# A change to a kernel

A Trainium2 kernel in raw Bass. Each change is traced through the code before it is run; then its result is given, and at the end why.

## The inputs

From the reference program:

~~~python
D_MODEL = 1024
BATCH = 1
SEQ = 1024
DEPTH = 2
CHUNK = 64
Q_BLOCK = 128
HEAD_DIM = 64
EPS = 1e-5
NEG = -1e30
A_HEADS = 4
A_V_DIM = 2 * HEAD_DIM
B_HEADS = 4
B_KV_HEADS = 2
B_GROUP = B_HEADS // B_KV_HEADS
B_WINDOW = 128
B_WIN_CHUNKS = B_WINDOW // CHUNK
C_HEADS = 4
N_ALIBI = A_HEADS + B_HEADS
D_MIX = A_HEADS * A_V_DIM + B_HEADS * HEAD_DIM + C_HEADS * HEAD_DIM
D_FF = 4 * D_MODEL
SPLIT_SIZES = (
    A_HEADS * 2 * HEAD_DIM,
    A_HEADS * 2 * HEAD_DIM,
    A_HEADS * A_V_DIM,
    B_HEADS * HEAD_DIM,
    B_KV_HEADS * HEAD_DIM,
    B_KV_HEADS * HEAD_DIM,
    C_HEADS * HEAD_DIM,
    C_HEADS * HEAD_DIM,
    C_HEADS * HEAD_DIM,
    C_HEADS,
)
D_IN = sum(SPLIT_SIZES)
kernel_name = "hybrid_diff_swa_sink_fox_block"
_drawn_inputs = setup_inputs
def setup_inputs(seed: int = 0) -> dict:
    key = jax.random.key(seed)
    ks = jax.random.split(key, 13)
    nrm = jax.random.normal
    f32 = jnp.float32
    x = nrm(ks[0], (BATCH, SEQ, D_MODEL), f32)
    w_in = nrm(ks[1], (DEPTH, D_MODEL, D_IN), f32) * D_MODEL ** -0.5
    a_lambda = 0.1 * nrm(ks[2], (DEPTH, 4, HEAD_DIM), f32)
    a_subln = 1.0 + 0.02 * nrm(ks[3], (DEPTH, A_V_DIM), f32)
    b_sinks = 0.5 * nrm(ks[4], (DEPTH, B_HEADS), f32)
    c_fbias = 3.0 + 0.5 * nrm(ks[5], (DEPTH, C_HEADS), f32)
    w_out = nrm(ks[6], (DEPTH, D_MIX, D_MODEL), f32) * D_MIX ** -0.5
    g_mix = 1.0 + 0.02 * nrm(ks[7], (DEPTH, D_MODEL), f32)
    g_mlp = 1.0 + 0.02 * nrm(ks[8], (DEPTH, D_MODEL), f32)
    w_up = nrm(ks[9], (DEPTH, D_MODEL, D_FF), f32) * D_MODEL ** -0.5
    w_down = nrm(ks[10], (DEPTH, D_FF, D_MODEL), f32) * D_FF ** -0.5
    g_final = 1.0 + 0.02 * nrm(ks[11], (D_MODEL,), f32)
    return {"x": x, "w_in": w_in, "a_lambda": a_lambda, "a_subln": a_subln, "b_sinks": b_sinks,
            "c_fbias": c_fbias, "w_out": w_out, "g_mix": g_mix, "g_mlp": g_mlp,
            "w_up": w_up, "w_down": w_down, "g_final": g_final}
def setup_inputs(seed=0):
    import zlib
    import numpy as np
    out = dict(_drawn_inputs(seed))
    spreads = {}
    factors = {'a_subln': 4.618, 'b_sinks': 37.517, 'g_final': 23.147, 'c_fbias': 22.976, 'g_mlp': 4.792}
    for name, (base, spread) in spreads.items():
        noise = np.random.default_rng([zlib.crc32(name.encode()), seed]).standard_normal(out[name].shape)
        drawn = base * np.exp(spread * noise) if base else spread * noise
        out[name] = __import__('jax').numpy.asarray(drawn.astype(out[name].dtype))
    for name, factor in factors.items():
        out[name] = (out[name] * factor).astype(out[name].dtype)
    return out
~~~

## The kernel

This version passes the check below. Parts that the changes do not touch are left out, as marked.

~~~python
import math
from contextlib import ExitStack
import numpy as np
import concourse.bass as bass
from concourse import mybir
F32 = mybir.dt.float32
F32R = mybir.dt.float32r
ALU = mybir.AluOpType
ACT = mybir.ActivationFunctionType
AX = mybir.AxisListType
P = 128
BANK = 512
KB = 1024
class Half:
    def __init__(self, index, step, units, slab=None, side=0):
        self.index, self.step, self.units, self.slab, self.side = index, step, units, slab, side
        self.blocks = sum(n for _, _, n in units)
        self.last = False
# ... lines 19 to 22 left out
        self.step, self.first, self.half = step, first, half
        self.values = None
        self.pieces, self.ends, self.ended, self.split = [], None, None, []
        self.turns_v = None
# ... lines 27 to 30 left out
def hybrid_encoder(nc, x, w_in, a_lambda, a_subln, b_sinks, c_fbias, w_out, g_mix, g_mlp,
                   w_up, w_down, g_final, out):
    _, S, D = x.shape
    DEPTH = w_in.shape[0]
    HD = a_lambda.shape[2]
# ... lines 36 to 40 left out
    NC = D // P
    NQ = S // P
# ... lines 43 to 46 left out
    OFF_BQ = OFF_AV + AH * 2 * HD
# ... lines 48 to 56 left out
    ORDER = [("B", 0), ("B", 1), ("C", 0), ("C", 1), ("A", 0), ("A", 1), ("A", 2), ("A", 3)]
    PAIRS = len(ORDER)
    FIRST_A = 4
# ... lines 60 to 63 left out
    Q, K, V_ = 0, 1, 2
    SLABS = [None, (0, Q), (0, K), (0, V_), (1, Q), (2, K), (2, Q), (2, V_)]
# ... lines 66 to 77 stand in the diff
    EVACS = IN + NPARTIAL + 8 + GROUPS * 2 * NC
    FFN_LOAD, FFN_DONE, FFN_EVAC = IN + 9, IN + 8, IN + NPARTIAL + 8
    NSPLIT = IN - 1
    NTURNS = sum(1 for s in SLABS if s and s[1] == V_)
    def slab_of(p, kind):
        return SLABS.index((0 if ORDER[p][0] == "B" and kind != Q else p, kind))
# ... lines 84 to 89 left out
    NT = PAIRS * NQ
# ... lines 91 to 93 left out
        return i + 1 - blocks, blocks
    def phases(t):
# ... lines 96 to 106 stand in the diff
        halves.append(Half(len(halves), step, units, slab, side))
        return halves[-1]
    for t in range(NT + 1):
        mine = []
        if t:
            grp, b = ORDER[(t - 1) // NQ][0], window(t - 1)[1]
            if grp == "A":
                mine = [add_half(t - 1, [(0, at, min(4, b - at))]) for at in range(0, b, 4)]
            elif 2 * b <= 4:
                mine = [add_half(t - 1, [(0, 0, b), (1, 0, b)])]
            else:
                mine = [add_half(t - 1, [(j, at, min(4, b - at))]) for j in range(2) for at in range(0, b, 4)]
            mine[-1].last = True
        for slab in MIX_AT.get(t, []):
            mine += [add_half(None, [(0, 4 * side, 4)], slab, side) for side in range(2)]
        for k, half in enumerate(mine or [None]):
# ... lines 123 to 128 left out
    for h in halves:
        if h.slab is None:
            h.used = used
            used += 1
            same = [o.used + 1 for o in halves[:h.index] if o.slab is None and (o.index - h.index) % 2 == 0]
            h.frees = same[-1] if same else 0
# ... lines 135 to 185 stand in the diff
        for j in range(2):
            at = (j + 2 if len(now) >= 4 else j) if wide else 0
            now[min(at, len(now) - 1)].exps.append(j)
        now[1 if wide and len(now) >= 4 else 0].second = wide
    def load_done(n):
        return n if n < EXTRA else n - 1
# ... lines 192 to 196 left out
    with ExitStack() as ctx:
        def sem(name):
            return ctx.enter_context(nc.semaphore(name))
        base = (nc.sbuf_base + 31) // 32 * 32
        def place(name, shape, offset, dtype=F32):
            return nc.alloc_sbuf_tensor_at(name, shape, dtype, offset=base + offset)
        W_AT, REGION_AT, PT_AT = 0, (20 * KB, 84 * KB), 148 * KB
        TMP_AT, RMS_AT, GATE_AT, X_AT, T_AT = 156 * KB, 160 * KB, 164 * KB, 168 * KB, 200 * KB
# ... lines 205 to 215 left out
        first_rows = place("first_rows", [P, NQ, D], REGION_AT[1])
# ... lines 217 to 223 left out
        causal_raw = place("causal_raw", [P, P], PT_AT)
        lam_raw = place("lam_raw", [P, DEPTH * 4 * HD], PT_AT + 4 * KB)
        lam_prod_place = place("lam_prod", [P, DEPTH * 2 * HD], PT_AT + 6 * KB)
        sq_sum = place("sq_sum", [P, S], TMP_AT)
        part = place("part", [P, S], TMP_AT)
# ... lines 229 to 236 stand in the diff
        def small(name, shape, dtype=F32):
            t = place(name, shape, cursor[0], dtype)
            cursor[0] += (4 * int(np.prod(shape[1:])) + 31) // 32 * 32
            assert base + cursor[0] <= nc.sbuf_usable_end
            return t
        ident = small("ident", [P, P])
        ident_r = small("ident_r", [P, P], F32R)
        ones = small("ones", [P, 1])
        far = small("far", [P, S])
        near = small("near", [P, 2 * P])
        causal = small("causal", [P, P], F32R)
        NPAR = (2 * DEPTH + 1) * NC
        param = small("param", [P, 64])
        mix_gain = small("mix_gain", [P, DEPTH * NC])
        q_scale = small("q_scale", [P, PAIRS])
# ... lines 252 to 258 left out
        rms_col = small("rms_col", [P, NQ])
# ... lines 260 to 263 left out
        row_sum = small("row_sum", [P, 8])
        sink_exp = small("sink_exp", [P, 8])
        inv_sum = small("inv_sum", [P, 8])
        lam_ratio = small("lam_ratio", [P, 8])
        a_sum = small("a_sum", [P, AH * NQ])
        o_sq = small("o_sq", [P, AH * NQ])
        o_inv = small("o_inv", [P, AH * NQ])
        wait_slot = small("wait_slot", [P, 1])
        par_raw = place("par_raw", [64, P], TMP_AT)
        ps = [ctx.enter_context(nc.psum_tensor(f"ps{i}", [P, 2 * BANK], F32)) for i in range(4)]
        w_loaded = sem("w_loaded")
        w_hi_done = sem("w_hi_done")
        w_split = sem("w_split")
        slab_done = sem("slab_done")
# ... lines 278 to 313 left out
        o_summed = sem("o_summed")
        o_normed = sem("o_normed")
        o_squared = sem("o_squared")
# ... lines 317 to 322 left out
        setup_pool = sem("setup_pool")
        setup_dve = sem("setup_dve")
        setup_act = sem("setup_act")
        setup_pe = sem("setup_pe")
# ... lines 327 to 332 left out
        def w_slot(l, done):
            return (DONE * l + done) % 2
# ... lines 335 to 339 left out
        def _(sp):
# ... lines 341 to 358 left out
            for l in range(DEPTH):
                win = w_dram(w_in, l)
                def load_proj(s):
                    if s == 0:
                        return load(l, s, halves_of(win[:, :, D_IN - P:D_IN]))
                    p, kind = SLABS[s]
                    grp, n = ORDER[p]
                    if grp == "B" and kind == Q:
                        at = OFF_BQ + HD * n
# ... lines 368 to 373 left out
                if l == 0:
                    sp.dma_start(lam_raw[:], a_lambda.rearrange("(o l) k d -> o (l k d)", o=1).to_broadcast([P, DEPTH * 4 * HD])).then_inc(bc_loaded, 16)
                    sp.dma_start(sink_raw[:], b_sinks.rearrange("(o l) h -> o (l h)", o=1).to_broadcast([P, DEPTH * BH])).then_inc(bc_loaded, 16)
# ... lines 377 to 382 left out
                def load_out(k):
                    load(l, OUT + k if k < 4 else OUT + k + 1, halves_of(wo[:, :, k * P:(k + 1) * P]))
# ... lines 385 to 387 left out
                for k in range(3):
                    load_out(k)
                for c in range(LATE):
                    restore(c)
                load_out(3)
# ... lines 393 to 403 stand in the diff
                    with sp.Fori(0, NC // 2) as m:
                        for j in range(2):
# ... lines 406 to 412 left out
                sp.dma_start(out_rows[:, :, i * w:(i + 1) * w], rows[:, :, i * w:(i + 1) * w]).then_inc(out_done, 16)
            sp.wait_ge(out_done, 4 * 16)
        @block.gpsimd
        def _(pool):
            pool.memset(par_raw[:], 0.0).then_inc(setup_pool, 1)
            pool.memset(ident[:], 0.0).then_inc(setup_pool, 1)
            pool.memset(causal_raw[:], 0.0).then_inc(setup_pool, 1)
            pool.iota(far[:], [[-1, S]], base=S - P, channel_multiplier=1,
                      allow_small_or_imprecise_dtypes=True).then_inc(setup_pool, 1)
            pool.iota(near[:], [[-1, 2 * P]], base=P, channel_multiplier=1,
                      allow_small_or_imprecise_dtypes=True).then_inc(setup_pool, 1)
            pool.wait_ge(setup_pool, 5)
            pool.affine_select(out=ident[:], in_=ident[:], compare_op=ALU.not_equal, fill=1.0, base=0,
                               pattern=[[-1, P]], channel_multiplier=1).then_inc(setup_pool, 1)
            pool.affine_select(out=causal_raw[:], in_=causal_raw[:], compare_op=ALU.is_ge, fill=NEG, base=0,
                               pattern=[[-1, P]], channel_multiplier=1).then_inc(setup_pool, 1)
            def norm_squares(n):
                for k in range(NC):
                    pool.wait_ge(squared, NC * n + k + 1)
                    if k == 0:
                        if n:
                            pool.wait_ge(ss_done, n)
                        nc.gpsimd.tensor_tensor(sq_sum[:], ring[0][:], ones[:, 0:1].to_broadcast([P, S]),
                                                ALU.mult).then_inc(sq_added, 1)
                    else:
                        pool.wait_ge(sq_added, NC * n + k)
                        nc.gpsimd.tensor_tensor(sq_sum[:], sq_sum[:], ring[k % 2][:], ALU.add).then_inc(sq_added, 1)
# ... lines 440 to 446 stand in the diff
                    o = o_out[:, FIRST_A + n].rearrange("p (b e) -> p b e", e=P)
                    nc.gpsimd.tensor_tensor(o, o, o_inv[:, n * NQ:(n + 1) * NQ].unsqueeze(2).to_broadcast([P, NQ, P]),
                                            ALU.mult).then_inc(o_scaled, 1)
                for n in range(2, IN):
# ... lines 451 to 453 left out
                for n in range(OUT, OUT + 3):
                    low_weights(n)
                scale_head(2)
                low_weights(OUT + 3)
                pool.wait_ge(w_hi_done, LOADS * l + EXTRA + 1)
# ... lines 459 to 464 stand in the diff
        def _(act):
            A = nc.scalar
            def split_load(l, n):
                act.wait_ge(w_loaded, 32 * LOADS * l + 32 * n + 32)
                if n == EXTRA:
                    A.activation(xw_hi[:].rearrange("p i k n -> p (i k) n"), w_raw[:, 0:2 * NPARTIAL],
                                 ACT.Copy).then_inc(w_hi_done, 1)
                    return
                d = load_done(n)
                if DONE * l + d > 1:
                    act.wait_ge(slab_done, DONE * l + d - 1)
                A.activation(w_hi[:, w_slot(l, d)], w_raw[:], ACT.Copy).then_inc(w_hi_done, 1)
            def prepare(n, k, c, h_hi, gain, square=True):
                if square:
                    if NC * n + k >= 2:
                        act.wait_ge(sq_added, NC * n + k - 1)
                    A.activation(ring[k % 2][:], xt[:, c], ACT.Square).then_inc(squared, 1)
# ... lines 482 to 510 left out
            for l in range(DEPTH):
                here, there = l % 2, (l + 1) % 2
                q_hi, k_hi, v_parts, probs = q_his[there], k_his[there], v_partss[there], probss[there]
                def part_high(s):
                    p, kind = SLABS[s]
                    if kind == V_:
                        act.wait_ge(v_turned, NTURNS * l + sum(1 for z in SLABS[1:s + 1] if z[1] == V_))
                        A.activation(v_parts[:, kv_slot(p), :, 0], ps[1][:].rearrange("p (b d) -> p b d", d=P),
                                     ACT.Copy).then_inc(part_hi, 1)
                        return
                    act.wait_ge(evacuated, EVACS * l + s + 1)
                    dst = q_hi[:, q_slot(p)] if kind == Q else k_hi[:, kv_slot(p)]
                    A.activation(dst, part[:], ACT.Copy).then_inc(part_hi, 1)
# ... lines 524 to 547 left out
                def exponentials(t, j):
                    p, i = t // NQ, t % NQ
                    grp, n = ORDER[p]
                    width, at = window(t)[1] * P, (2 * t + j) % 8
                    act.wait_ge(max_done, NT * l + t + 1)
                    total = a_sum[:, n * NQ + i:n * NQ + i + 1] if grp == "A" and j == 0 else row_sum[:, at:at + 1]
# ... lines 554 to 560 left out
                def half_high(half):
                    act.wait_ge(turned, NHALF * l + half.index + 1)
                    bank = bank_of(l, half)
                    src = ps[2][:, BANK * bank:BANK * bank + half.blocks * P]
                    if half.slab is not None:
                        c = chunk_of(half.slab)
                        A.activation(wide_hi[here][:, half.slab, at_slab(half)], src, ACT.Copy,
                                     scale=mix_gain[:, NC * l + c:NC * l + c + 1]).then_inc(pt_hi_done, 1)
                        return
                    if NUSED * l + half.frees:
                        act.wait_ge(pt_used, NUSED * l + half.frees)
                    A.activation(pt_hi[:, bank, 0:half.blocks], src.rearrange("p (b q) -> p b q", q=P),
                                 ACT.Copy).then_inc(pt_hi_done, 1)
                def finish_o(t):
                    p, i = t // NQ, t % NQ
                    grp, n = ORDER[p]
                    act.wait_ge(o_summed, NT * l + t + 1)
# ... lines 578 to 584 stand in the diff
                    for j in range(2):
                        at = i * P + (HD * n if grp == "B" else HD * j)
                        o = o_out[:, j if grp == "B" else p, at:at + HD]
                        e = A.activation(o, o, ACT.Copy, scale=inv_sum[:, (2 * t + j) % 8:(2 * t + j) % 8 + 1])
                    e.then_inc(o_normed, 1)
                def rms_of_heads(n0, n1):
# ... lines 591 to 611 stand in the diff
                    half_high(half)
                h_hi = wide_hi[there]
# ... lines 614 to 620 stand in the diff
                u_hi = wide_hi[here]
                def next_weights(k, j):
                    act.wait_ge(w_loaded, 32 * (LOADS * l + FFN_LOAD + 2) + 32 * k + 32)
                    act.wait_ge(slab_done, DONE * l + FFN_DONE + 1 + k)
                    A.activation(w_hi[:, w_slot(l, FFN_DONE + j)], w_raw[:], ACT.Copy).then_inc(w_hi_done, 1)
# ... lines 626 to 666 left out
        def _(dve):
# ... lines 668 to 676 left out
            dve.wait_ge(setup_pool, 5)
# ... lines 678 to 682 left out
            V.memset(near[:, 0:CHUNK], NEG)
            V.memset(near[CHUNK:P, CHUNK:P], NEG)
            dve.wait_ge(setup_pe, 1)
            V.tensor_copy(param[:], ps[1][:, 0:64])
            dve.wait_ge(setup_pool, 7)
            V.tensor_copy(ident_r[:], ident[:])
            V.tensor_copy(causal[:], causal_raw[:])
            V.drain()
            def split_load(l, n):
                dve.wait_ge(w_hi_done, LOADS * l + n + 1)
                j = w_slot(l, load_done(n))
                V.tensor_tensor(w_lo[:, j], w_raw[:], w_hi[:, j].bitcast(F32), ALU.subtract).then_inc(w_split, 1)
# ... lines 695 to 698 left out
            def invert_rms(n):
                dve.wait_ge(rms_done, n + 1)
                V.reciprocal(rms_col[:], rms_col[:]).then_inc(rms_inverted, 1)
            for c in range(NC):
                dve.wait_ge(x_turned, c + 1)
                V.tensor_copy(xt[:, c], ps[2 + c % 2][:]).then_inc(x_ready, 1)
# ... lines 705 to 709 left out
            for l in range(DEPTH):
# ... lines 711 to 713 left out
                def evacuate(s):
# ... lines 715 to 717 left out
                    p, kind = SLABS[s]
                    src = ps[s % 2 if s < 4 else 1]
# ... lines 720 to 725 left out
                def part_low(s):
                    p, kind = SLABS[s]
                    dve.wait_ge(part_hi, NSPLIT * l + s)
                    if kind == V_:
                        e = V.tensor_tensor(v_parts[:, kv_slot(p), :, 1], ps[1][:].rearrange("p (b d) -> p b d", d=P),
                                            v_parts[:, kv_slot(p), :, 0].bitcast(F32), ALU.subtract)
                    elif kind == Q:
                        e = V.tensor_tensor(q_lo[:, q_slot(p)], part[:], q_hi[:, q_slot(p)].bitcast(F32), ALU.subtract)
                    else:
                        e = V.tensor_tensor(k_lo[:, kv_slot(p)], part[:], k_hi[:, kv_slot(p)].bitcast(F32), ALU.subtract)
                    e.then_inc(split_done, 1)
# ... lines 737 to 855 left out
                def sum_values(t):
# ... lines 857 to 868 left out
                    else:
                        dst = o_out[:, p, i * P:(i + 1) * P].rearrange("p (m e) -> p m e", e=HD)
# ... lines 871 to 882 left out
                def add_out(k):
                    dve.wait_ge(x_back[k], 16 * (l + 1))
                    dve.wait_ge(slab_done, DONE * l + OUT + k + 1)
                    V.tensor_tensor(xt[:, k], ps[1][:], xt[:, k], ALU.add).then_inc(evacuated, 1)
                dve.wait_ge(x_spilled, 16 * NC * (l + 1))
                for s in slots:
# ... lines 889 to 893 left out
                    if s.first and t:
                        if ORDER[(t - 1) // NQ][0] == "A":
                            combine(t - 1)
                        else:
# ... lines 898 to 904 stand in the diff
                            evacuate(s.ends)
                        else:
# ... lines 907 to 912 stand in the diff
                        lambdas()
                    if t in SCALE_AT and s.first:
# ... lines 915 to 921 stand in the diff
                V.drain()
                o = o_out[:, PAIRS - 1].rearrange("p (b e) -> p b e", e=P)
                V.tensor_tensor(o, o, o_inv[:, 3 * NQ:4 * NQ].unsqueeze(2).to_broadcast([P, NQ, P]),
# ... lines 925 to 929 left out
                for f, c in enumerate(OFIN):
                    dve.wait_ge(x_back[c], 16 * (l + 1))
                    if c < NPARTIAL:
                        lasts += 1
                        dve.wait_ge(last_done, NPARTIAL * l + lasts)
                    else:
# ... lines 936 to 942 stand in the diff
                u_hi, u_lo = wide_hi[here], wide_lo[here]
                def next_weights(k, j):
                    dve.wait_ge(w_hi_done, LOADS * l + FFN_LOAD + 3 + k)
                    z = w_slot(l, FFN_DONE + j)
                    V.tensor_tensor(w_lo[:, z], w_raw[:], w_hi[:, z].bitcast(F32), ALU.subtract).then_inc(w_split, 1)
                def hidden(g, m, j):
                    dve.wait_ge(slab_done, DONE * l + FFN_DONE + 16 * g + 2 * m + (j + 1))
# ... lines 950 to 969 left out
                for k in range(NC):
                    dve.wait_ge(slab_done, DONE * l + FFN_DONE + 16 * (GROUPS - 1) + NC + k + 1)
                    V.tensor_tensor(xt[:, k], ps[k % 2][:], xt[:, k], ALU.add).then_inc(evacuated, 1)
# ... lines 973 to 980 left out
            for c in range(NC):
                dve.wait_ge(y_turned, c + 1)
                V.tensor_tensor(rows[:, :, c * P:(c + 1) * P], ps[FINAL_PS[c % 3]][:].rearrange("p (b d) -> p b d", d=P),
                                rms_col[:].unsqueeze(2).to_broadcast([P, NQ, P]), ALU.mult).then_inc(rows_done, 1)
        @block.tensor
        def _(pe):
            T = nc.tensor
            def turn(src, dst, count, done):
                for b in range(count):
                    tr = T.transpose(dst[:, b * P:(b + 1) * P], src[:, b * P:(b + 1) * P], ident[:])
                tr.then_inc(done, 1)
            def sum_squares(n):
                pe.wait_ge(sq_added, NC * n + NC)
                for b in range(NQ):
                    mm = T.matmul(ps[2][:, b:b + 1], sq_sum[:, b * P:(b + 1) * P], ones[:], start=True, stop=True)
                mm.then_inc(ss_done, 1)
            def spread_rms(n):
                pe.wait_ge(rms_inverted, n + 1)
                for b in range(NQ):
                    mm = T.matmul(ps[2][:, b * P:(b + 1) * P], rms_col[:, b:b + 1].to_broadcast([P, P]), ident[:],
                                  start=True, stop=True)
                mm.then_inc(rms_spread, 1)
            def accumulate(p, w0, w1, h0, h1, start, stop):
                for n, (w, h) in enumerate(((w0, h0), (w0, h1), (w1, h0))):
                    for t in range(S // BANK):
                        mm = T.matmul(ps[p][:, bass.ts(t, BANK)], w, h[:, bass.ts(t, BANK)],
                                      start=(start and n == 0), stop=(stop and n == 2))
                return mm
            pe.wait_ge(setup_pool, 6)
            pe.wait_ge(par_loaded, 16 * (2 * DEPTH + 3))
            T.transpose(ps[1][:, 0:64], par_raw[:], ident[0:64, 0:64]).then_inc(setup_pe, 1)
            def turn_x(c):
                if c % 2 == 0:
                    pe.wait_ge(x_loaded[c // 2], 16)
                if c >= 2:
                    pe.wait_ge(x_ready, c - 1)
                for b in range(NQ):
                    tr = T.transpose(ps[2 + c % 2][:, b * P:(b + 1) * P], first_rows[:, b, c * P:(c + 1) * P], ident[:])
                tr.then_inc(x_turned, 1)
            for l in range(DEPTH):
                here, there = l % 2, (l + 1) % 2
                h_hi, h_lo = wide_hi[here], wide_lo[here]
                q_hi, q_lo, k_hi, k_lo = q_his[there], q_los[there], k_his[there], k_los[there]
                v_parts, probs = v_partss[there], probss[there]
                def piece(s, c, p):
                    j = w_slot(l, s)
                    mm = accumulate(p, w_hi[:, j, c], w_lo[:, j, c], h_hi[:, c], h_lo[:, c], c == 0, c == NC - 1)
                    if c == NC - 1:
                        mm.then_inc(slab_done, 1)
                def project(s):
                    pe.wait_ge(w_split, LOADS * l + s + 1)
# ... lines 1032 to 1085 left out
                def dense(pieces):
                    for s, c in pieces:
# ... lines 1088 to 1105 left out
                        mm = accumulate(1, w_hi[:, j, chunk_of(c)], w_lo[:, j, chunk_of(c)], wide_hi[here][:, c],
                                        wide_lo[here][:, c], c == 0, c == LATE - 1)
                        if c == LATE - 1:
                            mm.then_inc(slab_done, 1)
                def turn_half(half):
# ... lines 1111 to 1113 left out
                    if half.slab is not None:
                        if half.slab < FIRST_A:
                            pe.wait_ge(o_normed, NQ * FIRST_A * l + NQ * (half.slab + 1 if half.slab >= 2 else 2))
                        else:
                            pe.wait_ge(o_scaled, AH * l + half.slab - FIRST_A + 1)
                        src = o_out[:, half.slab]
                    elif ORDER[half.step // NQ][0] == "A":
                        pe.wait_ge(combined, NQ * AH * l + half.step - NQ * FIRST_A + 1)
                    at = BANK * bank
                    for j, b0, n in half.units:
                        if half.slab is None:
                            src = probs[:, (2 * half.step + j) % 4]
                            if ORDER[half.step // NQ][0] != "A":
                                pe.wait_ge(exp_done, 2 * NT * l + 2 * half.step + j + 1)
                        for b in range(b0, b0 + n):
                            tr = T.transpose(ps[2][:, at:at + P], src[:, b * P:(b + 1) * P], ident[:])
                            at += P
                    tr.then_inc(turned, 1)
                def values(half):
                    t = half.step
                    p, i = t // NQ, t % NQ
# ... lines 1135 to 1137 left out
                    if i == 0:
                        pe.wait_ge(split_done, NSPLIT * l + slab_of(p, V_))
                    if half.units[0][:2] == (0, 0) and NT * l + t >= 2:
                        pe.wait_ge(o_summed, NT * l + t - 1)
                    bank, at = bank_of(l, half), 0
                    w = P if grp == "A" else HD
                    for j, b0, n in half.units:
                        o = ps[3][:, BANK * (t % 2) + 2 * w * j:BANK * (t % 2) + 2 * w * (j + 1)]
                        e = slice(0, P) if grp == "A" else slice(j * HD, (j + 1) * HD)
                        for b in range(b0, b0 + n):
                            T.matmul(o.rearrange("p (h e) -> p h e", h=2), pt_hi[:, bank, at],
                                     v_parts[:, kv_slot(p), k0 + b, :, e], start=(b == 0), stop=False)
                            mm = T.matmul(o[:, 0:w], pt_lo[:, bank, at], v_parts[:, kv_slot(p), k0 + b, 0, e],
                                          start=False, stop=(b == blocks - 1))
                            at += 1
                    mm.then_inc(pt_used, 1)
                def out_piece(k, slab, p, start, stop):
                    j = w_slot(l, OUT + k)
                    return accumulate(p, w_hi[:, j, chunk_of(slab)], w_lo[:, j, chunk_of(slab)], wide_hi[here][:, slab],
                                      wide_lo[here][:, slab], start, stop)
                for s in slots:
# ... lines 1159 to 1162 left out
                    if s.turns_v is not None:
                        pe.wait_ge(evacuated, EVACS * l + slab_of(s.turns_v, V_) + 1)
                        turn(part, ps[1], NQ, v_turned)
                    dense(s.pieces[:early])
                    if s.second:
                        scores(t, 1)
                    dense(s.pieces[early:])
# ... lines 1170 to 1198 stand in the diff
                    p = FINAL_OUT_PS[f]
                    if f == 2:
                        pe.wait_ge(o_summed, NT * (l + 1))
                    else:
                        pe.wait_ge(evacuated, EVACS * l + IN + NPARTIAL + f - 2)
                    if k < NPARTIAL:
                        for i in range(2):
                            mm = accumulate(p, xw_hi[:, i, k], xw_lo[:, i, k], wide_hi[here][:, LATE + i],
                                            wide_lo[here][:, LATE + i], i == 0, i == 1)
                        mm.then_inc(last_done, 1)
                        continue
                    pe.wait_ge(w_split, LOADS * l + OUT + k + 2)
                    for slab in range(NC):
                        mm = out_piece(k, slab, p, slab == 0, slab == NC - 1)
                    mm.then_inc(slab_done, 1)
                f_hi, f_lo = wide_hi[there], wide_lo[there]
                u_hi, u_lo = wide_hi[here], wide_lo[here]
                def up(g, m, j, between=None):
# ... lines 1217 to 1220 left out
                    for n, c in enumerate(OFIN):
# ... lines 1222 to 1225 left out
                        mm = accumulate(j, w_hi[:, z, c], w_lo[:, z, c], f_hi[:, c], f_lo[:, c], n == 0, n == NC - 1)
# ... lines 1227 to 1262 left out
def kernel(**inputs):
# ... lines 1264 to 1267 left out
    for name in _INS:
        a = np.ascontiguousarray(inputs[name])
        arrays[f"in_{name}_dram"] = a
        args.append(nc.dram_tensor(f"in_{name}_dram", a.shape, mybir.dt.from_np(a.dtype), kind="ExternalInput").ap())
    shape = inputs["x"].shape
    args.append(nc.dram_tensor("out_0_dram", shape, F32, kind="ExternalOutput").ap())
# ... lines 1274 to 1276 left out
~~~

## The check

Each version is built for the chip and then run in the instruction-level simulator with its race detector on. The run must end, and the outputs must be finite and agree with the reference within bounds. A version can fail by a data race, a semaphore race, a deadlock, NaN or inf, wrong values, a read of memory that it has not written, or a refusal by the build. The simulator fills memory that was never written with NaN and refuses most reads of bytes that still belong to an earlier tile. The race detector takes semaphore waits and drains, with what follows from them, as order. Queue order serves between TensorE's matmuls and transposes, except in the row-tile case below; on another engine it does not order a compute instruction's write after an earlier compute instruction's read, whatever the distance. It also counts as data races, when nothing orders them, two engines on one PSUM bank and 32-partition quadrant, reads included; two matmuls from different row tiles of one tiling mode into one bank and quadrant; and two Pool instructions in which different Q7 cores both read or both write the same 16 partitions, the cores being counted from each operand's start partition. A wait on an engine's compute instruction covers its earlier compute instructions. Most reads of SBUF or PSUM bytes last written under another tensor's name are refused, padding included.

## Change 1, to the kernel above

~~~diff
--- before.py
+++ after.py
@@ -66,12 +66,11 @@
     for p in range(3, PAIRS):
         SLABS += [(p, Q), (p, K), (p, V_)]
     IN = len(SLABS)
-    FILL = [[4, 5], [6, 7]] + [[8 + 3 * n, 9 + 3 * n, 10 + 3 * n] for n in range(5)]
     OUT = IN
     EXTRA = IN + 4
     LATE = 6
-    NPARTIAL = 3
-    OFIN = [3, 4, 0, 5, 1, 6, 2, 7]
+    NPARTIAL = 4
+    OFIN = [4, 5, 0, 1, 6, 2, 7, 3]
     FINAL_OUT_PS = [0, 1, 3, 0, 1, 3, 0, 1]
     LOADS = IN + 9 + GROUPS * 2 * NC
     DONE = IN + 8 + GROUPS * 2 * NC
@@ -96,11 +95,10 @@
         return 1 if window(t)[1] <= 4 else 2
     PHASE0 = [sum(phases(u) for u in range(t)) for t in range(NT + 1)]
     NPHASE = PHASE0[NT]
-    PIECES = {0: [2] * 8, 1: [2] * 8, 2: [0, 3, 3, 3, 3, 4, 4, 4], 3: [3, 3, 3, 3, 3, 3, 3, 3]}
-    for p in range(FIRST_A, PAIRS - 1):
-        PIECES[p] = [2, 3, 3, 3, 3, 3, 3, 4]
-    PIECES[PAIRS - 1] = [2, 2, 2, 2, 2, 2, 3, 3]
-    MIX_AT = {54: [0], 55: [1, 2], 56: [3, 4], 57: [5], 61: [6]}
+    PIECES = {0: [2] * 8, 1: [3, 3, 2, 3, 3, 2, 0, 4], 2: [2, 2, 3, 3, 2, 4, 4, 4], 3: [4, 3, 3, 2, 2, 3, 3, 4],
+              4: [4, 3, 3, 2, 3, 3, 2, 4], 5: [4, 3, 3, 2, 3, 3, 2, 4], 6: [4, 3, 3, 2, 3, 3, 2, 3],
+              7: [3, 3, 3, 2, 2, 2, 3, 3]}
+    MIX_AT = {53: [0, 1], 54: [2, 3], 55: [4, 5], 61: [6]}
     SCALE_AT = {FIRST_A * NQ + 2 * NQ + 3: (0, 2), FIRST_A * NQ + 3 * NQ + 2: (2, 3)}
     halves, slots = [], []
     def add_half(step, units, slab=None, side=0):
@@ -135,51 +133,52 @@
         else:
             mix_ready[h.slab] = h.index + 1
     NUSED = used
-    for p in range(PAIRS):
-        mine = [s for s in slots if s.step // NQ == p]
-        if p == PAIRS - 1:
-            todo = [(OUT + k, c) for k in range(NPARTIAL) for c in range(LATE)]
-        else:
-            todo = [(s, c) for s in FILL[p] for c in range(NC)]
-        held = 0
-        for i in range(NQ):
-            now = [s for s in mine if s.step % NQ == i]
-            want = PIECES[p][i] + held
-            for k, s in enumerate(now):
-                if i == 0 and k == 0 and p >= 2:
-                    continue
-                n = -(-want // (len(now) - k))
-                for _ in range(n):
-                    if not todo:
-                        break
-                    s.pieces.append(todo.pop(0))
-                    want -= 1
-                    if not todo or todo[0][0] != s.pieces[-1][0]:
-                        s.ends = s.pieces[-1][0]
-                        break
-            held = want
-        assert not todo and (p == PAIRS - 1 or held == 0), (p, todo, held)
-        if 2 <= p:
-            mine[0].turns_v = p
+    mix_slot = {s.half.slab: n for n, s in enumerate(slots) if s.half and s.half.slab is not None}
+    todo = [(s, c) for s in range(4, IN) for c in range(NC)] + [(OUT + k, c) for k in range(NPARTIAL) for c in range(LATE)]
+    held = 0
+    for t in range(NT):
+        now = [(n, s) for n, s in enumerate(slots) if s.step == t]
+        held += PIECES[t // NQ][t % NQ]
+        total = held
+        for k, (n, s) in enumerate(now):
+            if s.turns_v is not None:
+                continue
+            for _ in range(held - total + -(-total * (k + 1) // len(now))):
+                if not todo or (todo[0][0] == OUT and n < mix_slot[todo[0][1]] + 2):
+                    break
+                s.pieces.append(todo.pop(0))
+                held -= 1
+                if not todo or todo[0][0] != s.pieces[-1][0]:
+                    s.ends = s.pieces[-1][0]
+                    if s.ends < IN and SLABS[s.ends][1] == V_:
+                        slots[n + 1].turns_v = SLABS[s.ends][0]
+                    break
+    assert not todo and not held, (todo, held)
+    def load_of(done):
+        return done if done < EXTRA else done + 1
     last = None
     for n, s in enumerate(slots):
         s.values = last.half if last and last.half and last.half.slab is None else None
         if s.values and s.values.last:
             s.summed = s.values.step
         s.stored = last.summed if last else None
-        done = slots[n - 1].ends if n else None
-        if done is not None and (done >= IN or SLABS[done][1] != V_):
-            s.ended = done
-        if s.turns_v is not None:
-            assert s.ended is None
-            s.ended = slab_of(s.turns_v, V_)
-        if n and slots[n - 1].ends is not None:
-            e = slots[n - 1].ends
-            s.split = [e + 2] if e + 2 < EXTRA else []
-            if e + 2 == EXTRA - 1:
+        if last and last.ends is not None:
+            s.ended = last.ends
+            n2 = load_of(last.ends + 2)
+            slots[n + 2 if n2 == EXTRA + 1 else n].split.append(n2)
+            if last.ends + 2 == EXTRA - 1:
                 extra = slots[n + 3]
         last = s
-    extra.split = [EXTRA]
+    extra.split.append(EXTRA)
+    for n, s in enumerate(slots):
+        if s.ends is not None and s.ends < IN:
+            p, kind = SLABS[s.ends]
+            if kind == V_:
+                assert p < 3 or max(m for m, o in enumerate(slots) if o.values and o.values.step // NQ == p - 2) < n + 1
+                assert n + 1 <= min(m for m, o in enumerate(slots) if o.step == NQ * p)
+            else:
+                assert p < 2 or (p, kind) == (2, K) or s.step >= NQ * (p - 1)
+                assert n + 2 <= min(m for m, o in enumerate(slots) if o.step == NQ * p), (n, p, kind)
     for t in range(NT):
         now = [s for s in slots if s.step == t and (s.half is None or s.half.slab is None)]
         wide = phases(t) == 2
@@ -229,8 +228,7 @@
         xw_hi = place("xw_hi", [P, 2, NPARTIAL, P], RMS_AT, F32R)
         inv_rms = place("inv_rms", [P, S], RMS_AT)
         cum = place("cum", [P, S], GATE_AT)
-        o_junk = place("o_junk", [P, P], GATE_AT)
-        xw_lo = place("xw_lo", [P, 2, NPARTIAL, P], GATE_AT + KB, F32R)
+        xw_lo = place("xw_lo", [P, 2, NPARTIAL, P], GATE_AT, F32R)
         o_out = place("o_out", [P, PAIRS, S], X_AT)
         xt = place("xt", [P, NC, S], X_AT)
         cursor = [T_AT]
@@ -393,11 +391,12 @@
                 c0 = chunk_of(LATE)
                 load(l, EXTRA, [(w_raw[:, NPARTIAL * i:NPARTIAL * (i + 1)].rearrange("p a n -> p (a n)"),
                                  wo[:, c0 + i, 0:NPARTIAL * P]) for i in range(2)])
+                load_out(4)
                 restore(6)
-                load_out(4)
+                load_out(5)
+                load_out(6)
                 restore(7)
-                for k in range(5, NC):
-                    load_out(k)
+                load_out(7)
                 up = w_dram(w_up, l).rearrange("p c (g m j n) -> g m j p c n", g=GROUPS, j=2, n=P)
                 down = w_down[l].rearrange("(g c p) (m j n) -> g m j p c n", p=P, c=NC, j=2, n=P)
                 with sp.Fori(0, GROUPS) as g:
@@ -440,7 +439,7 @@
             for l in range(DEPTH):
                 def low_weights(n):
                     pool.wait_ge(w_hi_done, LOADS * l + n + 1)
-                    j = w_slot(l, n)
+                    j = w_slot(l, load_done(n))
                     nc.gpsimd.tensor_tensor(w_lo[:, j], w_raw[:], w_hi[:, j].bitcast(F32), ALU.subtract).then_inc(w_split, 1)
                 def scale_head(n):
                     pool.wait_ge(o_inv_done, 3 * l + (1 if n < 2 else 2))
@@ -459,6 +458,8 @@
                 nc.gpsimd.tensor_tensor(xw_lo[:].rearrange("p i k n -> p (i k) n"), w_raw[:, 0:2 * NPARTIAL],
                                         xw_hi[:].rearrange("p i k n -> p (i k) n").bitcast(F32),
                                         ALU.subtract).then_inc(w_split, 1)
+                low_weights(EXTRA + 1)
+                low_weights(EXTRA + 2)
                 norm_squares(2 * l)
                 norm_squares(2 * l + 1)
         @block.scalar
@@ -578,7 +579,7 @@
                     if grp == "A":
                         if NQ * (AH * l + n) + i:
                             act.wait_ge(o_squared, NQ * (AH * l + n) + i)
-                        A.activation(o_junk[:], o_out[:, p, i * P:(i + 1) * P], ACT.Square,
+                        A.activation(ps[3][:, BANK * (t % 2) + 2 * P:BANK * (t % 2) + 3 * P], o_out[:, p, i * P:(i + 1) * P], ACT.Square,
                                      accum_out=o_sq[:, n * NQ + i:n * NQ + i + 1]).then_inc(o_squared, 1)
                         return
                     act.wait_ge(inv_ready, NQ * FIRST_A * l + t + 1)
@@ -591,21 +592,25 @@
                     act.wait_ge(o_var, 3 * l + (1 if n0 == 0 else n0))
                     A.activation(o_inv[:, n0 * NQ:n1 * NQ], o_inv[:, n0 * NQ:n1 * NQ], ACT.Sqrt).then_inc(o_rms, 1)
                 for s in slots:
-                    if s.ended is not None and s.ended < IN:
+                    if s.turns_v is not None:
                         part_high(s.ended)
+                    ahead = s.half and s.half.slab is None and s.step > FIRST_A * NQ and s.step % NQ >= 4
+                    if ahead:
+                        half_high(s.half)
                     for j in s.exps:
                         exponentials(s.step, j)
                     if s.stored is not None:
                         finish_o(s.stored)
-                    if s.half:
+                    if s.half and not ahead:
                         half_high(s.half)
+                    if s.ended is not None and s.ended < IN and s.turns_v is None:
+                        part_high(s.ended)
                     for n in s.split:
                         split_load(l, n)
                     if s.step in SCALE_AT and s.first:
                         rms_of_heads(*SCALE_AT[s.step])
                 if slots[-1].summed is not None:
                     finish_o(slots[-1].summed)
-                split_load(l, EXTRA + 1)
                 finish_o(NT - 1)
                 rms_of_heads(3, 4)
                 for half in MIX_LAST:
@@ -614,7 +619,7 @@
                 for f, c in enumerate(OFIN):
                     act.wait_ge(evacuated, EVACS * l + IN + NPARTIAL + f + 1)
                     prepare(2 * l, f, c, h_hi, 2 * NC * l + NC + c)
-                    if c in (3, 4, 5):
+                    if c in (4, 5):
                         split_load(l, OUT + c + 3)
                     if c >= 6:
                         split_load(l, FFN_LOAD + c - 6)
@@ -898,7 +903,7 @@
                             invert_sums(t - 1)
                     if s.second:
                         biased_max(t, 1)
-                    if s.ended is not None and s.ended < IN:
+                    if s.turns_v is not None:
                         part_low(s.ended)
                     if s.ends is not None:
                         if s.ends < IN:
@@ -907,6 +912,8 @@
                             add_out(s.ends - OUT)
                     if s.half:
                         half_low(s.half)
+                    if s.ended is not None and s.ended < IN and s.turns_v is None:
+                        part_low(s.ended)
                     if s.summed is not None:
                         sum_values(s.summed)
                     if l == 0 and t == NQ and s.first:
@@ -915,7 +922,6 @@
                         variances(*SCALE_AT[t])
                     if t - 1 in SCALE_AT and s.first:
                         invert_heads(*SCALE_AT[t - 1])
-                split_load(l, EXTRA + 1)
                 sum_values(NT - 1)
                 variances(3, 4)
                 invert_heads(3, 4)
@@ -936,7 +942,7 @@
                         dve.wait_ge(slab_done, DONE * l + OUT + c + 1)
                     V.tensor_tensor(xt[:, c], ps[FINAL_OUT_PS[f]][:], xt[:, c], ALU.add).then_inc(evacuated, 1)
                     h_low(2 * NC * l + NC + f + 1, h_hi, h_lo, c, 2 * NC * l + NC + c)
-                    if c in (3, 4, 5):
+                    if c in (4, 5):
                         split_load(l, OUT + c + 3)
                     if c >= 6:
                         split_load(l, FFN_LOAD + c - 6)
@@ -1170,29 +1176,29 @@
                     if t == NT:
                         if s.first:
                             pe.wait_ge(scores_read, NPHASE * (l + 1))
-                            pe.wait_ge(w_split, LOADS * l + OUT + 4)
+                            pe.wait_ge(w_split, LOADS * l + EXTRA + 2)
                         for slab in (0, 1) if s.first else (2, 3):
-                            out_piece(3, slab, 0, slab == 0, False)
+                            out_piece(4, slab, 0, slab == 0, False)
                     if s.half:
                         turn_half(s.half)
                     if s.values:
                         values(s.values)
-                out_piece(3, 4, 0, False, False)
+                out_piece(4, 4, 0, False, False)
                 values(slots[-1].half)
-                out_piece(3, 5, 0, False, False)
+                out_piece(4, 5, 0, False, False)
                 pe.wait_ge(pt_split, NHALF * l + mix_ready[LATE])
-                out_piece(3, LATE, 0, False, False)
+                out_piece(4, LATE, 0, False, False)
                 pe.wait_ge(evacuated, EVACS * l + IN + NPARTIAL)
-                pe.wait_ge(w_split, LOADS * l + EXTRA + 2)
-                for slab in range(5):
-                    out_piece(4, slab, 1, slab == 0, False)
+                pe.wait_ge(w_split, LOADS * l + EXTRA + 3)
+                for slab in range(3):
+                    out_piece(5, slab, 1, slab == 0, False)
                 for half in MIX_LAST:
                     turn_half(half)
-                for slab in range(5, NC - 1):
-                    out_piece(4, slab, 1, False, False)
+                for slab in range(3, NC - 1):
+                    out_piece(5, slab, 1, False, False)
                 pe.wait_ge(pt_split, NHALF * (l + 1))
-                out_piece(3, NC - 1, 0, False, True).then_inc(slab_done, 1)
-                out_piece(4, NC - 1, 1, False, True).then_inc(slab_done, 1)
+                out_piece(4, NC - 1, 0, False, True).then_inc(slab_done, 1)
+                out_piece(5, NC - 1, 1, False, True).then_inc(slab_done, 1)
                 for f, k in enumerate(OFIN):
                     if f < 2:
                         continue
~~~

### Trace

1. Hunks in order.
 - Constants: `FILL` goes, `NPARTIAL` 3→4, `OFIN` is reordered.
 - `PIECES` and `MIX_AT` are retabled.
 - The schedule builder is rewritten: `pieces`, `ends`, `turns_v`, `ended`, `split`, new asserts.
 - `o_junk` goes; `xw_lo` moves to `GATE_AT`.
 - SP reorders `load_out` and `restore`.
 - Pool: `low_weights` uses `load_done(n)`; two more calls for EXTRA+1 and EXTRA+2.
 - ACT: `finish_o` puts its squares in `ps[3]`; `half_high` may run `ahead`; `part_high` moves; `split_load` calls shift.
 - DVE: `part_low` moves; one `split_load` goes.
 - PE: the tail uses outputs 4 and 5 instead of 3 and 4.

2. Schedule totals. `IN` = 8 + 5·3 = 23. `todo` is (23−4)·8 + 4·6 = 152 + 24 = 176. Rows of `PIECES` sum to 16, 20, 24, 24, 24, 24, 23, 21, which is 176. Through pair 6 that is 155, so OUT pieces begin around step 55, where slabs 0 to 3 were mixed at 53 and 54, and the `mix_slot + 2` guard holds the rest. Whether the final `held` reaches zero depends on that guard; pair 7 has spare slots, and nothing printed shows it failing. `slots[n + 1].turns_v` is set before slot n+1 is visited, so its `continue` takes effect.

3. Space for `NPARTIAL` 4. `xw_hi` is 2·4·128·4 = 4096 bytes per partition at 160 KB, ending exactly at `GATE_AT` 164 KB. `xw_lo` is 4096 bytes at 164 KB, ending at `X_AT` 168 KB. No overlap with `o_out`. `w_raw[:, 0:2 * NPARTIAL]` is 8 chunks of P, within the NC = 8 used elsewhere. The bytes of `cum` are overwritten under the `xw_lo` name by Pool before PE reads them after `w_split`. This closes on the `accumulate` reads following EXTRA's split.

4. Weight splits. EXTRA = OUT+4. After slab OUT+3 ends, `load_of(OUT + 5)` is OUT+6 = EXTRA+2; after OUT+2 ends it is OUT+5 = EXTRA+1. ACT does both highs in slots, Pool does both lows in order after EXTRA's. The tail then has only OUT+7 and OUT+8, matching `if c in (4, 5)`. PE waits `EXTRA + 2` for output 4 (load index EXTRA+1) and `EXTRA + 3` for output 5. The slot index now goes through `load_done`, needed once n exceeds EXTRA. The counts agree.

5. `part_low` after `half_low`, `part_high` after `finish_o`: both engines issue the parts in slab order, with V handled at the start of the slot whose `turns_v` is set on ACT, and before `half_low` in that slot on DVE. Increments of `part_hi` and `split_done` keep their order, and the new asserts give each Q or K two slots before use. No cycle is seen.

6. The new output of `finish_o`: `A.activation(ps[3][:, BANK * (t % 2) + 2 * P: ... + 3 * P], ... ACT.Square`. It is fp32, legal for ScalarE into PSUM. Columns 256 to 383 of a bank; for group A, `values` writes columns 0 to 255 (w = 128, j = 0). The columns are disjoint, yet it is the same bank and all four quadrants. The Trainium skill's PSUM page says two engines on one bank and quadrant collide even at disjoint columns, and that the chip does not arbitrate. So `finish_o(t)` must be ordered against `values(t + 2)`, the next matmuls in that bank.

7. Which waits give that order? `values(t + 2)` executes `pe.wait_ge(o_summed, NT * l + (t + 2) - 1)`, i.e. the count t+1, reached when `sum_values(t)` completes. `finish_o(t)` waits for the same count t+1. Both are released together, so `o_summed` does not separate them. `finish_o` increments `o_squared`; no printed PE line waits on it. The remaining route is the P^T data: ACT `half_high`, then DVE `half_low`, then PE `values`. That covers `finish_o(t)` only if ACT issued it before the `half_high` concerned.

8. First A steps of a head, say head 1 (base step 40), steps written as i. Up to i = 3 there is one half per step, placed in the slot of step i+1.
 - Slot 2: half 1.
 - Slot 3: half 2; `values` half 1; summed 1.
 - Slot 4: half 3; `values` half 2; summed 2; stored 1.
 - Slot 5a: half 4a; `values` half 3; summed 3; stored 2.
 - Slot 5b: half 4b; `values` half 4a; stored 3.
 For an early step: `finish_o(0)` falls in slot 3, where `3 % NQ >= 4` is false, so it precedes `half_high` of half 2, and `values(2)` in slot 4 follows that half. Ordered.

9. Slot 4: `ahead` is true (44 > 32, 44 % 8 = 4). ACT issues `half_high(half 3)`, the exponentials of step 4, and then `finish_o(1)`. PE in slot 5a runs `values(half 3)`, t = 43, bank 1, the same bank as t = 41. Its half data depends on `half_high(half 3)`, which now precedes `finish_o(1)`. Could another wait on that PE path cover it? `turn_half(4a)` waits `combined` for step 4, which rests on the exponentials of step 4; `window(43)[1]` is 4, so step 4 has one slot and both exponentials sit in it, still before `finish_o(1)`. Nothing covers it.

10. Slot 5a likewise: `half_high(4a)` is ahead of `finish_o(2)`; `values(4a)` in 5b writes bank 0 for t = 44, shared with t = 42. The `turn_half(4b)` before it needs `combined` of step 4 again, also earlier. Unordered too.

11. Later steps. `finish_o(3)` is in 5b; `values(5a)` in 6b needs `half_high` from slot 6a, issued after 5b. `finish_o(4)` is in 6b; `values(6a)` in 7b needs `half_high` from 7a. Both are ordered. So the exposure is at the change from one half to two, at heads 0 to 3 in both layers (head 0: step 36 > 32).

12. Lines 1135–1137 and 1111–1113 on PE are left out; the printed code shows `k0`, `blocks`, `grp` and a P^T wait still to be set there, and the first trio has room for about that. No printed line supplies an `o_squared` wait to PE.

13. Weighing. The tables, space and weight splits hold. The ScalarE squares in `ps[3]` against the TensorE `values` two steps on are unordered by any printed semaphore, because `ahead` moves `half_high` in front of `finish_o`. The detector judges by order rather than timing, so a data race on a PSUM bank is forecast, at the first A head.

Verdict before the run: it fails with a data race (chance of passing: 14 in 100).

### Result

The version failed with a data race.

~~~text
PsumBankConflict: PSUM bank conflict (core 0): PE WRITE(ps3) and the earlier Activation WRITE(ps3) both use PSUM bank 6, partitions 0-31, and nothing orders them: the earlier instruction is Activation instruction #306 and engine PE is only synchronized with Activation instructions through #304.
Prior Instruction I-1446 : ACT Activation wait:S[o_squared]>=2 out=[dt.float32@ps3_set+256:[[1024, 128], [1, 128]], dt.float32@o_sq_115_set+2:[[32, 128], [1, 1]]] in=[dt.float32@o_out_87_set+4352:[[8192, 128], [1, 128]], 0, 1, 0] func=ActivationFunctionType.Square  update:S[o_squared]++1
Current Instruction I-9167 :  PE Matmult wait:S[o_summed]>=35 out=[dt.float32@ps3_set:[[1024, 128], [1, 256]]] in=[dt.float32r@v_parts1_65_set+2048:[[4096, 128], [1, 256]], dt.float32r@pt_hi_73_set:[[1024, 128], [1, 128]]] start_tensor_calc=True stop_tensor_calc=False tile_size=(128, 128) tile_position=(0, 0) 
~~~

## Trying a fix

Step 10 found this fault. Activation #306 is `finish_o(34)` (wait 2, column `o_sq` +2); the Matmult waiting for `o_summed` 35 opens `values(36)` in bank 6. PE must also wait for `o_squared` 3. Putting that wait in `values` covers step 9 as well and keeps `ahead`.

~~~diff
--- before.py
+++ after.py
@@ -1146,4 +1146,6 @@
                     if half.units[0][:2] == (0, 0) and NT * l + t >= 2:
                         pe.wait_ge(o_summed, NT * l + t - 1)
+                        if t >= NQ * FIRST_A + 2:
+                            pe.wait_ge(o_squared, NQ * AH * l + t - NQ * FIRST_A - 1)
                     bank, at = bank_of(l, half), 0
                     w = P if grp == "A" else HD
~~~

The count is exactly the one that `finish_o(t - 2)` leaves, so its PSUM write precedes the first matmul of step t. That square stands in an ACT slot before PE's slot for `values(t)`, so no cycle should arise. At the tail, the wait on `pt_split` for the last mix half already follows `finish_o(NT - 1)` in ACT order. The main risk is a second fault, in the retabled schedule or a left-out wait, that the first race hid. Chance of passing: 77 in 100.

The patched version passed the check.

The pass confirms that the `o_squared` wait orders the reported pair and builds no deadlock; the patched version was not run on a chip. It cures the fault and keeps both `ahead` and the squares in `ps[3]`. At heads 0, 1 and 2 it orders the pair of step 9 a second time, since `part_high` already gave that order. PE gives up starting `values(t)` ahead of the square of step t − 2.

## Why change 1 failed

The check and the Trainium skill's PSUM page give the rule: two engines on one bank and quadrant need an order between them, at disjoint columns too. Before the change `o_junk` was in SBUF, so the square touched no PSUM bank, and `half_high` came after `finish_o` on ACT. On a chip, overlap in time would raise `PSUM_COLLISION`, status 1004, by that page; this was not run.

The trace in hindsight. Steps 6, 7 and 10 decided it: step 10's pair, moved from head 1 to head 0, is the reported one.

Step 9 is false where it says "Nothing covers it". For its pair at head 0 (33 against 35), the pieces reach 96 at step 35, so slab 15 ends there. In slot 36 ACT issues `part_high(15)` after `finish_o(33)`, DVE waits for it in `part_low(15)` before `combine(36)`, and PE waits for `combined` in 37a. Heads 1 and 2 align alike: 120 pieces at step 43 and 144 at step 51. Step 7's "The remaining route is the P^T data" is too narrow for the same reason: `part_high` is another route from ACT to PE.

Step 12 guessed at left-out lines; the result settles that they give no order for the reported pair. Step 11's reach to all heads and both layers was not tested by a run of its own; the patched version puts the wait at each A step from the third of head 0 on, in both layers.

To carry over. When scratch output moves into PSUM, check every read or write by another engine in that bank and quadrant for an order against the scratch write. For a later access, that is a wait on the scratch write, or on a compute instruction or an explicit drain issued after it on the same engine, directly or through another engine. A hoisted producer on the same queue can take away that cover, and a nearby wait through a third engine can restore it for one step only.
